# A change to a kernel

A Trainium2 kernel in Tile for eight cores. Each change is traced through the code before it is run; then its result is given, and at the end why.

## The inputs

From the reference program:

~~~python
D_MODEL = 1024
BATCH = 1
SEQ = 1024
DEPTH = 1
HEAD_DIM = 64
N_HEADS_A = 8
N_HEADS_B = 4
N_HEADS_MEM = 4
W_A = N_HEADS_A * HEAD_DIM
W_B = N_HEADS_B * HEAD_DIM
W_M = N_HEADS_MEM * HEAD_DIM
MIX_WIDTH = W_A + W_B + W_M
DILATED_PATTERNS = ((128, 1), (512, 4), (2048, 16))
N_IDX_HEADS = 8
IDX_DIM = 64
TOPK_MAX = 256
N_MEM = 256
Q_BLOCK = 128
RMS_EPS = 1e-6
SPLIT_SIZES = (W_A, W_A, W_A, W_B, HEAD_DIM, HEAD_DIM, W_M, MIX_WIDTH,
               N_IDX_HEADS * IDX_DIM, IDX_DIM, N_IDX_HEADS)
IN_COLS = W_A * 3 + W_B + 2 * HEAD_DIM + W_M + MIX_WIDTH + N_IDX_HEADS * IDX_DIM + IDX_DIM + N_IDX_HEADS
kernel_name = "hybrid_dilated_dsa_memory_block"
_drawn_inputs = setup_float32
def setup_float32(seed: int = 0) -> dict:
    key = jax.random.key(0)
    ks = jax.random.split(key, 8)
    f32 = jnp.float32
    x = jax.random.normal(ks[0], (BATCH, SEQ, D_MODEL), f32)
    mem = jax.random.normal(ks[1], (BATCH, N_MEM, D_MODEL), f32)
    g_in = 1.0 + 0.01 * jax.random.normal(ks[2], (DEPTH, D_MODEL), f32)
    g_mem = 1.0 + 0.01 * jax.random.normal(ks[3], (DEPTH, D_MODEL), f32)
    w_in = jax.random.normal(ks[4], (DEPTH, D_MODEL, IN_COLS), f32) * (D_MODEL ** -0.5)
    w_mem_kv = jax.random.normal(ks[5], (DEPTH, D_MODEL, 2 * W_M), f32) * (D_MODEL ** -0.5)
    w_out = jax.random.normal(ks[6], (DEPTH, MIX_WIDTH, D_MODEL), f32) * (MIX_WIDTH ** -0.5)
    g_final = 1.0 + 0.01 * jax.random.normal(ks[7], (D_MODEL,), f32)
    return {"x": x, "mem": mem, "g_in": g_in, "g_mem": g_mem, "w_in": w_in,
            "w_mem_kv": w_mem_kv, "w_out": w_out, "g_final": g_final}
def setup_float32(seed=0):
    import zlib
    import numpy as np
    out = dict(_drawn_inputs(seed))
    spreads = {}
    factors = {'g_in': 4.214, 'g_mem': 8.0, 'g_final': 5.722}
    for name, (base, spread) in spreads.items():
        noise = np.random.default_rng([zlib.crc32(name.encode()), seed]).standard_normal(out[name].shape)
        drawn = base * np.exp(spread * noise) if base else spread * noise
        out[name] = __import__('jax').numpy.asarray(drawn.astype(out[name].dtype))
    for name, factor in factors.items():
        out[name] = (out[name] * factor).astype(out[name].dtype)
    return out
def setup_inputs():
    return {k: jnp.asarray(v).astype(jnp.bfloat16) for k, v in setup_float32(0).items()}
~~~

## The kernel

This version passes the check below. Lines that stand in the diff are not repeated here, as marked.

~~~python
# ... lines 1 to 3 stand in the diff
from concourse.replica_groups import get_cc_xor_peer_info
BF = mybir.dt.bfloat16
FH = mybir.dt.float16
F32 = mybir.dt.float32
AF = mybir.ActivationFunctionType
OP = mybir.AluOpType
AX = mybir.AxisListType
GROUPS = [list(range(8))]
T = 1024
NIT = 7
NEG = -60000.0
def input_shard_spec():
    ax = ("core_a", "core_b", "hbm")
    return {"x": (None, ax, None), "mem": (None, ax, None)}
def _toeplitz():
    q = np.arange(128)[:, None]
    u = np.arange(1024)[None, :]
    d = q - u + 896
    m = ((d >= 0) & (d <= 128)).astype(int) + ((d >= 0) & (d <= 512) & (d % 4 == 0)) + ((d >= 0) & (d % 16 == 0))
    return np.where(m > 0, np.log(np.maximum(m, 1)), NEG).astype(np.float16)
def kernel(tc, ins, outs):
    nc = tc.nc
    x, mem, w, wkv, wo = ins["x"][0], ins["mem"][0], ins["w_in"][0], ins["w_mem_kv"][0], ins["w_out"][0]
    gin, gmem, gfin = ins["g_in"], ins["g_mem"], ins["g_final"]
    pid = nc.sync.partition_id()
    c_id = nc.inline_tensor(np.eye(128, dtype=np.float16), name="c_id")
    c_T = nc.inline_tensor(_toeplitz(), name="c_T")
    kr = np.stack([np.ones(T), np.arange(T)]).astype(np.float16)
    c_kr = nc.inline_tensor(kr, name="c_kr")
    qb = np.zeros((2, 4, 128), np.float16)
    for h in range(4):
        qb[1, h] = 2.0 ** (-2 * (h + 1))
    c_qb = nc.inline_tensor(qb, name="c_qb")
    qa = np.zeros((8, 2, T), np.float16)
    for h in range(8):
        qa[h, 1] = 2.0 ** (-(h + 1))
# ... lines 40 to 52 stand in the diff
        def small(shape=(128, 512), dt=F32):
            return psm.tile(list(shape), dt, name="small")
        def mm(out, lhsT, rhs, start, stop):
            nc.tensor.matmul(out, lhsT=lhsT, rhs=rhs, start=start, stop=stop)
        def after(load, inst):
# ... lines 58 to 111 stand in the diff
            nc.vector.tensor_tensor_reduce(out=junk[:, 512:1024], in0=src[:, 512:1024], in1=src[:, 512:1024], scale=1.0,
                                           scalar=1024 * 1e-6, op0=OP.mult, op1=OP.add, accum_out=ss[:, 1:2])
            ms = sb.tile([n, 1], F32, name=name + "_ms")
# ... lines 115 to 123 stand in the diff
                pt = small((128, 4, n), FH)
# ... lines 125 to 157 stand in the diff
        wIs = sb.tile([128, 8], F32, name="wIs")
        nc.vector.tensor_copy(wIs[:], ps[:, 0:8])
        diag = sb.tile([128, 8, 128], FH, name="diag")
        for h in range(8):
# ... lines 162 to 243 stand in the diff
        for k in range(8):
# ... lines 245 to 369 stand in the diff
        nc.vector.tensor_scalar(out=msy[:], in0=ssy[:, 0:1], scalar1=ssy[:, 1:2], scalar2=1.0 / 1024, op0=OP.add, op1=OP.mult)
# ... lines 371 to 395 stand in the diff
~~~

## The check

Each version is built for the chip and then run in the instruction-level simulator with its race detector on. The run must end, and the outputs must be finite and agree with the reference within bounds. A version can fail by a data race, a semaphore race, a deadlock, NaN or inf, wrong values, a read of memory that it has not written, or a refusal by the build. The simulator fills memory that was never written with NaN and refuses most reads of bytes that still belong to an earlier tile. Tile gives a tile its slot at its first write; tiles of one tag take their slots in the order in which the code first writes them, while other ready work may be reordered; a deadlock over slots is found when the kernel is built.

## Change 1, to the kernel above

~~~diff
--- before.py
+++ after.py
@@ -1,3 +1,4 @@
+from contextlib import ExitStack
 import numpy as np
 import concourse.bass as bass
 from concourse import mybir
@@ -40,13 +41,15 @@
     c_qa = nc.inline_tensor(qa, name="c_qa")
     tk = (np.arange(8)[:, None] * 128 + np.arange(128)[None]).astype(np.float32)[:, :, None]
     c_tok = nc.inline_tensor(tk, name="c_tok")
-    w3 = np.broadcast_to((3.0 ** -(np.arange(NIT) + 1.0))[None], (128, NIT)).astype(np.float32)
-    c_w3 = nc.inline_tensor(np.ascontiguousarray(np.concatenate([w3, 2 * w3, np.broadcast_to(np.arange(8.0)[None], (128, 8))], 1).astype(np.float32)), name="c_w3")
+    w3 = 3.0 ** -(np.arange(NIT + 1) + 1.0)
+    tab = np.concatenate([w3[:NIT], w3[1:] - w3[:NIT], 2 * w3[1:] - w3[:NIT], [2 * w3[0]], np.arange(8.0)])
+    c_w3 = nc.inline_tensor(np.tile(tab[None], (128, 1)).astype(np.float32), name="c_w3")
     with (
         tc.sbuf_pool(name="sb", bufs=1) as sb,
         tc.sbuf_pool(name="wk", bufs=3) as wk,
-        tc.psum_pool(name="pbig", bufs=3) as pbig,
-        tc.psum_pool(name="psm", bufs=2) as psm,
+        tc.psum_pool(name="pbig", bufs=2) as pbig,
+        tc.psum_pool(name="psm", bufs=4) as psm,
+        ExitStack() as es,
     ):
         def big(dt=F32):
             return pbig.tile([128, 1024], dt, name="big")
@@ -58,54 +61,66 @@
             tc.add_manual_dep(load.ins, inst.ins.name,
                               mybir.DependencyInfo(mybir.DependencyClass.Sync, mybir.DependencyReason.DATA),
                               reason="later load")
+        ET = mybir.EngineType
         wr = w.rearrange("(k p) c -> p k c", p=128)
         xo = sb.tile([128, 1024], BF, name="xo")
-        nc.sync.dma_start(out=xo[:], in_=x)
         ident = sb.tile([128, 128], FH, name="ident")
-        nc.sync.dma_start(out=ident[:], in_=c_id[:])
         g16 = sb.tile([16, 128], BF, name="g16")
-        nc.sync.dma_start(out=g16[0:8, :], in_=gin[0].rearrange("(k p) -> k p", p=128))
-        nc.sync.dma_start(out=g16[8:16, :], in_=gmem[0].rearrange("(k p) -> k p", p=128))
         wI = sb.tile([128, 8, 584], BF, name="wI")
-        nc.sync.dma_start(out=wI[:], in_=wr[:, :, 3200:3784])
         mo = sb.tile([32, 1024], BF, name="mo")
-        nc.sync.dma_start(out=mo[:], in_=mem)
         tok = sb.tile([128, 1], F32, name="tok")
-        nc.sync.dma_start(out=tok[:], in_=c_tok[bass.ds(pid, 1), :, :].rearrange("a p b -> (a p) b"))
-        w3t = sb.tile([128, 2 * NIT + 8], F32, name="w3t")
-        nc.sync.dma_start(out=w3t[:], in_=c_w3[:])
+        w3t = sb.tile([128, 3 * NIT + 9], F32, name="w3t")
+        wB = sb.tile([128, 8, 384], BF, name="wB")
         wA = sb.tile([128, 8, 4, 64], BF, name="wA")
-        for i, off in enumerate((0, 512, 1024, 2176)):
-            nc.sync.dma_start(out=wA[:, :, i, :], in_=wr[:, :, bass.ds(pid * 64 + off, 64)])
+        wM = sb.tile([128, 8, 256], BF, name="wM")
+        wKV = sb.tile([128, 8, 512], BF, name="wKV")
+        tmask = sb.tile([128, 1024], FH, name="tmask")
+        wG = sb.tile([128, 8, 512], BF, name="wG")
+        woT = sb.tile([128, 8, 1024], BF, name="woT")
+        gf = sb.tile([128, 1024], BF, name="gf")
         kA = sb.tile([66, 1024], FH, name="kA")
         kB = sb.tile([66, 1024], FH, name="kB")
         qA = sb.tile([66, 1024], FH, name="qA")
         qB = sb.tile([66, 4, 128], FH, name="qB")
-        nc.sync.dma_start(out=kA[64:66, :], in_=c_kr[:])
-        nc.sync.dma_start(out=kB[64:66, :], in_=c_kr[:])
-        nc.sync.dma_start(out=qA[64:66, :], in_=c_qa[bass.ds(pid, 1), :, :].rearrange("a p b -> (a p) b"))
-        nc.sync.dma_start(out=qB[64:66, :, :], in_=c_qb[:])
+        recv1 = sb.tile([128, 8, 128], FH, name="recv1")
+        hAll = sb.tile([128, 8, 8, 128], FH, name="hAll")
+        recv3 = sb.tile([128, 8, 322], FH, name="recv3")
+        rA = sb.tile([128, 8, 64], FH, name="rA")
+        yall = [sb.tile([128, 8, 256], BF, name=f"yall{c}") for c in range(4)]
+        es.enter_context(tc.manual_schedule(engines={ET.PE, ET.Activation, ET.DVE, ET.Pool, ET.SP}))
+        cc = es.enter_context(tc.collective(
+            replica_groups=GROUPS, sems=8,
+            shared_outs=[recv1[:], hAll[:], recv3[:], rA[:]] + [t[:] for t in yall]))
+        sem = cc.sems
+        ld = nc.sync.dma_start
+        ld(out=xo[:], in_=x)
+        ld(out=ident[:], in_=c_id[:])
+        ld(out=g16[0:8, :], in_=gin[0].rearrange("(k p) -> k p", p=128))
+        ld(out=g16[8:16, :], in_=gmem[0].rearrange("(k p) -> k p", p=128))
+        ld(out=wI[:], in_=wr[:, :, 3200:3784])
+        ld(out=tok[:], in_=c_tok[bass.ds(pid, 1), :, :].rearrange("a p b -> (a p) b"))
+        ld(out=w3t[:], in_=c_w3[:])
+        ld(out=mo[:], in_=mem)
+        ld(out=wB[:], in_=wr[:, :, 1536:1920])
+        ld(out=kA[64:66, :], in_=c_kr[:])
+        ld(out=kB[64:66, :], in_=c_kr[:])
+        ld(out=qA[64:66, :], in_=c_qa[bass.ds(pid, 1), :, :].rearrange("a p b -> (a p) b"))
+        ld(out=qB[64:66, :, :], in_=c_qb[:])
         nhalf = sb.tile([128, 1], F32, name="nhalf")
         nc.gpsimd.memset(nhalf[:], -0.5)
         io = sb.tile([128, 1024], F32, name="io")
         nc.gpsimd.iota(io[:], pattern=[[1, 1024]], base=0, channel_multiplier=0, allow_small_or_imprecise_dtypes=True)
-        qM = sb.tile([65, 4, 128], FH, name="qM")
-        nc.gpsimd.memset(qM[64:65, :, :], 0.0)
-        kM = sb.tile([65, 4, 256], FH, name="kM")
-        nc.gpsimd.memset(kM[64:65, :, :], 1.0)
         vA = sb.tile([128, 8, 65], FH, name="vA")
         nc.gpsimd.memset(vA[:, :, 64:65], 2.0)
-        vB = sb.tile([128, 8, 65], FH, name="vB")
-        nc.gpsimd.memset(vB[:, :, 64:65], 2.0)
-        vM = sb.tile([128, 8, 65], FH, name="vM")
-        nc.gpsimd.memset(vM[:, :, 64:65], 2.0)
-        yall = sb.tile([128, 8, 1024], BF, name="yall")
-        nc.gpsimd.memset(yall[:], 0.0)
+        vM = sb.tile([128, 4, 2, 65], FH, name="vM")
+        nc.gpsimd.memset(vM[:, :, :, 64:65], 2.0)
+        send3 = sb.tile([128, 322], FH, name="send3")
+        nc.gpsimd.memset(send3[64:128, 0:128], 0.0)
+        nc.gpsimd.memset(send3[:, 192:194], 2.0)
         gp = small()
         mm(gp[:, 0:16], g16[:], ident[0:16, 0:16], True, True)
         g32 = sb.tile([128, 2, 8], F32, name="g32")
-        nc.vector.tensor_copy(g32[:].rearrange("p a b -> p (a b)"), gp[:, 0:16])
-        def norm_T(src, n, gsel, name):
+        def norm_stats(src, n, name):
             junk = sb.tile([n, 1024], BF, name=name + "_j")
             ss = sb.tile([n, 2], F32, name=name + "_ss")
             nc.scalar.activation(junk[:, 0:512], src[:, 0:512], AF.Square, accum_out=ss[:, 0:1])
@@ -115,9 +130,11 @@
             nc.vector.tensor_scalar(out=ms[:], in0=ss[:, 0:1], scalar1=ss[:, 1:2], scalar2=1.0 / 1024, op0=OP.add, op1=OP.mult)
             r = sb.tile([n, 1], F32, name=name + "_r")
             nc.gpsimd.tensor_tensor(out=r[:], in0=ms[:], in1=nhalf[0:n, :], op=OP.pow)
+            return r
+        def norm_T(src, r, n, gsel, name):
             xn = sb.tile([n, 1024], FH, name=name + "_xn")
             hT = sb.tile([128, 8, n], FH, name=name + "_hT")
-            last = None
+            pts = []
             for half in range(2):
                 hs = slice(half * 512, half * 512 + 512)
                 nc.vector.tensor_scalar(out=xn[:, hs], in0=src[:, hs], scalar1=r[:, 0:1], scalar2=None, op0=OP.mult)
@@ -125,33 +142,31 @@
                 for k in range(4):
                     kk = half * 4 + k
                     nc.tensor.transpose(pt[:, k, :], xn[:, kk * 128:(kk + 1) * 128], ident[0:n, 0:n])
-                last = nc.vector.tensor_tensor(
-                    out=hT[:, half * 4:half * 4 + 4, :], in0=pt[:],
-                    in1=g32[:, gsel, half * 4:half * 4 + 4].unsqueeze(2).to_broadcast([128, 4, n]), op=OP.mult)
-            return hT, last
-        hT, _ = norm_T(xo, 128, 0, "x")
+                pts.append(pt)
+            nc.vector.tensor_tensor(out=hT[:, 0:4, :], in0=pts[0][:],
+                                    in1=g32[:, gsel, 0:4].unsqueeze(2).to_broadcast([128, 4, n]), op=OP.mult)
+            for k in range(4):
+                nc.scalar.activation(hT[:, 4 + k, :], pts[1][:, k, :], AF.Copy, scale=g32[:, gsel, 4 + k:5 + k])
+            return hT
+        rx = norm_stats(xo, 128, "x")
+        nc.vector.tensor_copy(g32[:].rearrange("p a b -> p (a b)"), gp[:, 0:16])
+        hT = norm_T(xo, rx, 128, 0, "x")
         send1 = sb.tile([128, 128], FH, name="send1")
         ps = small()
         for k in range(8):
             mm(ps[0:64, 0:128], wI[:, k, 512:576], hT[:, k, :], k == 0, k == 7)
         nc.scalar.copy(send1[0:64, :], ps[0:64, 0:128])
         ev = nc.vector.tensor_copy(send1[64:128, :], ps[0:64, 0:128])
-        recv1 = sb.tile([128, 8, 128], FH, name="recv1")
-        with tc.collective(replica_groups=GROUPS, shared_outs=[recv1[:]], sems=1) as cc:
-            (s1,) = cc.sems
-            inc = cc.remote_dma_broadcast_einops(recv1[:], send1[:], remote_sem=s1, repeat="R p f -> S p R f")
-            cc.wait_inc(s1, inc, acquire=[recv1[:]])
-        hAll = sb.tile([128, 8, 8, 128], FH, name="hAll")
-        with tc.collective(replica_groups=GROUPS, shared_outs=[hAll[:]], sems=1) as cc:
-            (s2,) = cc.sems
-            inc = cc.remote_dma_broadcast_einops(hAll[:], hT[:], remote_sem=s2, repeat="R p k f -> S p R k f")
-            cc.wait_inc(s2, inc, acquire=[hAll[:]])
+        inc = cc.remote_dma_broadcast_einops(recv1[:], send1[:], remote_sem=sem[0], repeat="R p f -> S p R f")
+        cc.wait_inc(sem[0], inc, acquire=[recv1[:]])
+        inc = cc.remote_dma_broadcast_einops(hAll[:], hT[:], remote_sem=sem[1], repeat="R p k f -> S p R k f")
+        cc.wait_inc(sem[1], inc, acquire=[hAll[:]])
         qI = sb.tile([128, 4, 128], FH, name="qI")
         for t in range(4):
             ps = small()
             for k in range(8):
                 mm(ps[:, 0:128], wI[:, k, t * 128:(t + 1) * 128], hT[:, k, :], k == 0, k == 7)
-            nc.scalar.activation(qI[:, t, :], ps[:, 0:128], AF.Copy, scale=0.125)
+            evq = nc.scalar.activation(qI[:, t, :], ps[:, 0:128], AF.Copy, scale=0.125)
         ps = small()
         for k in range(8):
             mm(ps[:, 0:8], hT[:, k, :], wI[:, k, 576:584], k == 0, k == 7)
@@ -162,82 +177,16 @@
             nc.vector.tensor_scalar(out=diag[:, h, :], in0=ident[:], scalar1=wIs[:, h:h + 1], scalar2=None, op0=OP.mult)
         caus = sb.tile([128, 1024], F32, name="caus")
         nc.vector.tensor_scalar(out=caus[:], in0=io[:], scalar1=tok[:, 0:1], scalar2=-1e30, op0=OP.is_gt, op1=OP.mult)
-        wB = sb.tile([128, 8, 640], BF, name="wB")
-        d = nc.sync.dma_start(out=wB[:], in_=wr[:, :, 1536:2176])
-        after(d, ev)
-        wkvr = wkv.rearrange("(k p) c -> p k c", p=128)
-        wKV = sb.tile([128, 8, 512], BF, name="wKV")
-        after(nc.sync.dma_start(out=wKV[:], in_=wkvr), ev)
-        tmask = sb.tile([128, 1024], FH, name="tmask")
-        after(nc.sync.dma_start(out=tmask[:], in_=c_T[:]), ev)
-        wG = sb.tile([128, 8, 512], BF, name="wG")
-        after(nc.sync.dma_start(out=wG[:], in_=wr[:, :, 2688:3200]), ev)
-        woT = sb.tile([128, 8, 1024], BF, name="woT")
-        after(nc.sync.dma_start(out=woT[:], in_=wo.rearrange("(k p) c -> p k c", p=128)), ev)
-        gf = sb.tile([128, 1024], BF, name="gf")
-        after(nc.sync.dma_start(out=gf[:], in_=gfin[:].unsqueeze(0).to_broadcast([128, 1024])), ev)
-        score = big()
-        for h in range(8):
-            lg = big()
-            po = (h % 2) * 64
-            for c in range(2):
-                mm(lg[:, c * 512:(c + 1) * 512], qI[po:po + 64, h // 2, :], recv1[po:po + 64, c * 4:(c + 1) * 4, :], True, True)
-            rl = wk.tile([128, 1024], FH, name="rl")
-            if h % 2 == 0:
-                nc.scalar.activation(rl[:], lg[:], AF.Relu)
-            else:
-                nc.vector.tensor_scalar(out=rl[:], in0=lg[:], scalar1=0.0, scalar2=None, op0=OP.max)
-            for c in range(2):
-                mm(score[:, c * 512:(c + 1) * 512], diag[:, h, :], rl[:, c * 512:(c + 1) * 512], h == 0, h == 7)
-        amax = sb.tile([128, 1], F32, name="amax")
-        nc.vector.tensor_reduce(out=amax[:], in_=score[:], axis=AX.X, op=OP.max, apply_absolute_value=True)
-        W = sb.tile([128, 2], F32, name="W")
-        nc.vector.tensor_scalar(out=W[:, 0:1], in0=amax[:], scalar1=2.002, scalar2=1e-20, op0=OP.mult, op1=OP.add)
-        nc.vector.tensor_scalar(out=W[:, 1:2], in0=W[:, 0:1], scalar1=0.5, scalar2=None, op0=OP.mult)
-        ssb = sb.tile([128, 1024], F32, name="ssb")
-        nc.vector.scalar_tensor_tensor(out=ssb[:], in0=score[:], scalar=W[:, 1:2], in1=caus[:], op0=OP.add, op1=OP.add)
-        wt = sb.tile([128, 2 * NIT], F32, name="wt")
-        nc.vector.tensor_scalar(out=wt[:], in0=w3t[:, 0:2 * NIT], scalar1=W[:, 0:1], scalar2=None, op0=OP.mult)
-        lo = wk.tile([128, 1], F32, name="lo")
-        nc.vector.memset(lo[:], 0.0)
-        jd = sb.tile([128, 1024], BF, name="jd")
-        ja = sb.tile([128, 1024], BF, name="ja")
-        for i in range(NIT):
-            p1 = wk.tile([128, 1], F32, name="p1")
-            np2 = wk.tile([128, 1], F32, name="np2")
-            nc.vector.scalar_tensor_tensor(out=np2[:], in0=lo[:], scalar=-1.0, in1=wt[:, NIT + i:NIT + i + 1], op0=OP.mult, op1=OP.subtract)
-            nc.vector.tensor_tensor(out=p1[:], in0=lo[:], in1=wt[:, i:i + 1], op=OP.add)
-            c2 = wk.tile([128, 1], F32, name="c2")
-            nc.scalar.activation(ja[:], ssb[:], AF.Sign, bias=np2[:, 0:1], scale=1.0, accum_out=c2[:])
-            c1 = wk.tile([128, 1], F32, name="c1")
-            nc.vector.tensor_scalar(out=jd[:], in0=ssb[:], scalar1=p1[:, 0:1], scalar2=None, op0=OP.is_ge, op1=OP.add, accum_out=c1[:])
-            a1 = wk.tile([128, 1], F32, name="a1")
-            nc.vector.scalar_tensor_tensor(out=a1[:], in0=c1[:], scalar=255.5, in1=wt[:, i:i + 1], op0=OP.is_ge, op1=OP.mult)
-            a2 = wk.tile([128, 1], F32, name="a2")
-            nc.vector.scalar_tensor_tensor(out=a2[:], in0=c2[:], scalar=-512.5, in1=wt[:, i:i + 1], op0=OP.is_ge, op1=OP.mult)
-            lo2 = wk.tile([128, 1], F32, name="lo")
-            nc.vector.scalar_tensor_tensor(out=lo2[:], in0=a1[:], scalar=a2[:, 0:1], in1=lo[:], op0=OP.add, op1=OP.add)
-            lo = lo2
-        hi = sb.tile([128, 1], F32, name="hi")
-        nc.vector.tensor_tensor(out=hi[:], in0=lo[:], in1=wt[:, NIT - 1:NIT], op=OP.add)
-        below = sb.tile([128, 1024], F32, name="below")
-        nlow = sb.tile([128, 1], F32, name="nlow")
-        nhi = sb.tile([128, 1], F32, name="nhi")
-        nc.vector.tensor_scalar(out=nhi[:], in0=hi[:], scalar1=-1.0, scalar2=None, op0=OP.mult)
-        nc.scalar.activation(ja[:], ssb[:], AF.Sign, bias=nhi[:, 0:1], scale=1.0, accum_out=nlow[:])
-        nc.vector.scalar_tensor_tensor(out=below[:], in0=ssb[:], scalar=hi[:, 0:1], in1=ssb[:], op0=OP.is_lt, op1=OP.mult)
-        top = sb.tile([128, 8], F32, name="top")
-        nc.vector.max(out=top[:], in_=below[:])
-        rk = sb.tile([128, 1], F32, name="rk")
-        nc.vector.tensor_scalar(out=rk[:], in0=nlow[:], scalar1=-0.5, scalar2=-256.0 - 1.0, op0=OP.mult, op1=OP.add)
-        oh = sb.tile([128, 8], F32, name="oh")
-        th = sb.tile([128, 1], F32, name="th")
-        nc.vector.scalar_tensor_tensor(out=oh[:], in0=w3t[:, 2 * NIT:2 * NIT + 8], scalar=rk[:, 0:1], in1=top[:], op0=OP.is_equal, op1=OP.mult, accum_out=th[:])
-        nc.vector.tensor_tensor(out=th[:], in0=th[:], in1=lo[:], op=OP.max)
-        sel = sb.tile([128, 1024], FH, name="sel")
-        nc.vector.tensor_scalar(out=sel[:], in0=ssb[:], scalar1=th[:, 0:1], scalar2=NEG, op0=OP.is_lt, op1=OP.mult)
-        send3 = sb.tile([128, 320], FH, name="send3")
-        nc.gpsimd.memset(send3[64:128, 192:320], 0.0)
+        first = ld(out=wKV[:], in_=wkv.rearrange("(k p) c -> p k c", p=128))
+        after(first, evq)
+        for i, off in enumerate((0, 512, 1024, 2176)):
+            ld(out=wA[:, :, i, :], in_=wr[:, :, bass.ds(pid * 64 + off, 64)])
+        ld(out=wG[:], in_=wr[:, :, 2688:3200])
+        ld(out=wM[:], in_=wr[:, :, 1920:2176])
+        ld(out=tmask[:], in_=c_T[:])
+        ld(out=woT[:], in_=wo.rearrange("(k p) c -> p k c", p=128))
+        ld(out=gf[:], in_=gfin[:].unsqueeze(0).to_broadcast([128, 1024]))
+        rm = norm_stats(mo, 32, "m")
         ps = small()
         for k in range(8):
             mm(ps[0:64, 0:128], wB[:, k, 256:320], hT[:, k, :], k == 0, k == 7)
@@ -245,125 +194,253 @@
             mm(ps[:, 128:192], hT[:, k, :], wB[:, k, 320:384], k == 0, k == 7)
         nc.scalar.copy(send3[0:64, 0:128], ps[0:64, 0:128])
         nc.scalar.copy(send3[:, 128:192], ps[:, 128:192])
-        mT, _ = norm_T(mo, 32, 1, "m")
+        ps = small()
+        for t in range(2):
+            for k in range(8):
+                mm(ps[:, t * 128:(t + 1) * 128], wB[:, k, t * 128:(t + 1) * 128], hT[:, k, :], k == 0, k == 7)
+        dv = qB[0:64, :, :].rearrange("p (t a) f -> p t a f", a=2)
+        for a in range(2):
+            nc.scalar.activation(dv[:, :, a, :], ps[a * 64:a * 64 + 64, 0:256].rearrange("p (t f) -> p t f", t=2), AF.Copy, scale=0.125)
+        mT = norm_T(mo, rm, 32, 1, "m")
+        score = [small(), small()]
+        rls = {}
+        def lgt(t):
+            pr, c = t // 2, t % 2
+            lg = big()
+            for a in range(2):
+                mm(lg[:, a * 512:(a + 1) * 512], qI[a * 64:a * 64 + 64, pr, :], recv1[a * 64:a * 64 + 64, c * 4:(c + 1) * 4, :], True, True)
+            rl = wk.tile([128, 1024], FH, name="rl")
+            if t in (1, 3, 5):
+                nc.vector.tensor_scalar(out=rl[:], in0=lg[:], scalar1=0.0, scalar2=None, op0=OP.max)
+            else:
+                nc.scalar.activation(rl[:], lg[:], AF.Relu)
+            rls[t] = rl
+        def acc(t):
+            pr, c = t // 2, t % 2
+            for a in range(2):
+                h = pr * 2 + a
+                mm(score[c][:], diag[:, h, :], rls[t][:, a * 512:(a + 1) * 512], h == 0, h == 7)
+        for t in range(10):
+            if t < 8:
+                lgt(t)
+            if t >= 2:
+                acc(t - 2)
         ps = small()
         for j in range(4):
             for k in range(8):
                 mm(ps[:, j * 32:(j + 1) * 32], wKV[:, k, j * 128:(j + 1) * 128], mT[:, k, :], k == 0, k == 7)
-        for h in range(4):
-            hp = slice((h % 2) * 64, (h % 2) * 64 + 64)
-            nc.scalar.copy(send3[64:128, h * 32:(h + 1) * 32], ps[hp, (h // 2) * 32:(h // 2) * 32 + 32])
-            nc.scalar.copy(send3[0:64, 192 + h * 32:192 + (h + 1) * 32], ps[hp, 64 + (h // 2) * 32:64 + (h // 2) * 32 + 32])
-        recv3 = sb.tile([128, 8, 320], FH, name="recv3")
-        with tc.collective(replica_groups=GROUPS, shared_outs=[recv3[:]], sems=1) as cc:
-            (s3,) = cc.sems
-            inc = cc.remote_dma_broadcast_einops(recv3[:], send3[:], remote_sem=s3, repeat="R p f -> S p R f")
-            cc.wait_inc(s3, inc, acquire=[recv3[:]])
-        for (dst, off) in ((qB, 0), (qM, 384)):
-            ps = small()
-            for t in range(2):
-                for k in range(8):
-                    mm(ps[:, t * 128:(t + 1) * 128], wB[:, k, off + t * 128:off + (t + 1) * 128], hT[:, k, :], k == 0, k == 7)
-            dv = dst[0:64, :, :].rearrange("p (t a) f -> p t a f", a=2)
-            for a in range(2):
-                nc.scalar.activation(dv[:, :, a, :], ps[a * 64:a * 64 + 64, 0:256].rearrange("p (t f) -> p t f", t=2), AF.Copy, scale=0.125)
-        def silu2(dst, src, n):
-            t1 = wk.tile([128, 512], FH, name="th1")
-            nc.scalar.activation(t1[:, 0:n], src, AF.Tanh, scale=0.5)
-            nc.vector.scalar_tensor_tensor(out=dst, in0=t1[:, 0:n], scalar=1.0, in1=src, op0=OP.add, op1=OP.mult)
+        nc.scalar.copy(send3[:, 194:322], ps[:, 0:128])
+        inc = cc.remote_dma_broadcast_einops(recv3[:], send3[:], remote_sem=sem[2], repeat="R p f -> S p R f")
+        cc.wait_inc(sem[2], inc, acquire=[recv3[:]])
+        am = sb.tile([128, 2], F32, name="am")
+        for c in range(2):
+            nc.vector.tensor_reduce(out=am[:, c:c + 1], in_=score[c][:], axis=AX.X, op=OP.max, apply_absolute_value=True)
+        W = sb.tile([128, 1], F32, name="W")
+        nc.vector.tensor_scalar(out=W[:], in0=am[:, 0:1], scalar1=am[:, 1:2], scalar2=1.001, op0=OP.max, op1=OP.mult)
+        ssb = sb.tile([128, 1024], F32, name="ssb")
+        wt = sb.tile([128, 3 * NIT + 1], F32, name="wt")
+        nc.vector.tensor_scalar(out=wt[:], in0=w3t[:, 0:3 * NIT + 1], scalar1=W[:, 0:1], scalar2=2.0, op0=OP.mult, op1=OP.mult)
+        for c in range(2):
+            cs = slice(c * 512, (c + 1) * 512)
+            nc.vector.scalar_tensor_tensor(out=ssb[:, cs], in0=score[c][:], scalar=W[:, 0:1], in1=caus[:, cs], op0=OP.add, op1=OP.add)
+        gA = sb.tile([128, 8, 64], FH, name="gA")
         gs = sb.tile([128, 512], FH, name="gs")
-        ps = small()
-        for k in range(8):
-            mm(ps[:], hT[:, k, :], wG[:, k, :], k == 0, k == 7)
-        silu2(gs[:], ps[:], 512)
-        nc.gpsimd.tensor_copy(kB[0:64, :].rearrange("p (r f) -> p r f", r=8), recv3[0:64, :, 0:128])
-        nc.gpsimd.tensor_copy(vB[:, :, 0:64], recv3[:, :, 128:192])
-        vMT = sb.tile([64, 4, 256], FH, name="vMT")
-        nc.scalar.copy(kM[0:64, :, :].rearrange("p h (r f) -> p h r f", r=8), recv3[64:128, :, 0:128].rearrange("p r (h f) -> p h r f", h=4))
-        nc.gpsimd.tensor_copy(vMT[:].rearrange("p h (r f) -> p h r f", r=8), recv3[0:64, :, 192:320].rearrange("p r (h f) -> p h r f", h=4))
-        pt = small((128, 8, 64), FH)
-        for h in range(4):
-            for b in range(2):
-                nc.tensor.transpose(pt[:, h * 2 + b, :], vMT[:, h, b * 128:(b + 1) * 128], ident[0:64, 0:64])
-        nc.scalar.copy(vM[:, :, 0:64], pt[:])
-        gA = sb.tile([128, 8, 64], FH, name="gA")
+        qM = sb.tile([128, 2, 128], FH, name="qM")
+        vMT = sb.tile([128, 2, 256], FH, name="vMT")
         wqk = wA[:].rearrange("p k a c -> p k (a c)")
-        for c in range(2):
+        def f_qk(c):
             ps = small()
             for k in range(8):
                 mm(ps[:], wqk[:, k, 0:128], hAll[:, c * 4:(c + 1) * 4, k, :], k == 0, k == 7)
             nc.scalar.activation(qA[0:64, c * 512:(c + 1) * 512], ps[0:64, :], AF.Copy, scale=0.125)
             nc.scalar.copy(kA[0:64, c * 512:(c + 1) * 512], ps[64:128, :])
-        for c in range(2):
+        def f_v(c):
             ps = small((128, 4, 128))
             for b in range(4):
                 for k in range(8):
                     mm(ps[:, b, :], hAll[:, c * 4 + b, k, :], wqk[:, k, 128:256], k == 0, k == 7)
+            t1 = wk.tile([128, 4, 64], FH, name="th2")
             nc.scalar.copy(vA[:, c * 4:(c + 1) * 4, 0:64], ps[:, :, 0:64])
-            t1 = wk.tile([128, 4, 64], FH, name="th2")
             nc.scalar.activation(t1[:], ps[:, :, 64:128], AF.Tanh, scale=0.5)
-            nc.vector.scalar_tensor_tensor(out=gA[:, c * 4:(c + 1) * 4, :], in0=t1[:], scalar=1.0, in1=ps[:, :, 64:128], op0=OP.add, op1=OP.mult)
-        def unit(q, kk, K, nb, v, mask, gate, dst):
-            n = nb * 128
+            return lambda: nc.vector.scalar_tensor_tensor(out=gA[:, c * 4:(c + 1) * 4, :], in0=t1[:], scalar=1.0, in1=ps[:, :, 64:128], op0=OP.add, op1=OP.mult)
+        def f_gate():
+            ps = small()
+            for k in range(8):
+                mm(ps[:], hT[:, k, :], wG[:, k, :], k == 0, k == 7)
+            t1 = wk.tile([128, 512], FH, name="th1")
+            nc.scalar.activation(t1[:], ps[:], AF.Tanh, scale=0.5)
+            return lambda: nc.vector.scalar_tensor_tensor(out=gs[:], in0=t1[:], scalar=1.0, in1=ps[:], op0=OP.add, op1=OP.mult)
+        def f_m():
+            ps = small()
+            for t in range(2):
+                for k in range(8):
+                    mm(ps[:, t * 128:(t + 1) * 128], wM[:, k, t * 128:(t + 1) * 128], hT[:, k, :], k == 0, k == 7)
+            nc.scalar.activation(qM[:].rearrange("p t f -> p (t f)"), ps[:, 0:256], AF.Copy, scale=0.125)
+            nc.gpsimd.tensor_copy(kB[0:64, :].rearrange("p (r f) -> p r f", r=8), recv3[0:64, :, 0:128])
+            nc.gpsimd.tensor_copy(vMT[:].rearrange("p t (r f) -> p t r f", r=8), recv3[:, :, 258:322].rearrange("p r (t f) -> p t r f", t=2))
+            pt = small((128, 4, 128), FH)
+            for t in range(2):
+                for b in range(2):
+                    nc.tensor.transpose(pt[:, t * 2 + b, :], vMT[:, t, b * 128:(b + 1) * 128], ident[:])
+            for b in range(2):
+                nc.scalar.copy(vM[:, :, b, 0:64].rearrange("p (t a) f -> p t a f", a=2),
+                               pt[:, :, :].rearrange("p (t b) (a f) -> p t b a f", b=2, a=2)[:, :, b])
+        oBM = sb.tile([128, 512], FH, name="oBM")
+        oA = sb.tile([128, 8, 64], FH, name="oA")
+        seq = [("A", i) for i in range(8)] + [("M", 0)] + [("B", i) for i in range(4)]
+        st = {}
+        def u_S(j):
+            kind, i = seq[j]
             S = big()
-            for c0 in range(0, n, 512):
-                c1 = min(n, c0 + 512)
-                mm(S[:, c0:c1], q[0:K], kk[0:K, c0:c1], True, True)
-            nm = wk.tile([128, 1], FH, name="nm")
-            if mask is not None:
-                mx = wk.tile([128, 1], F32, name="mx")
-                junk = wk.tile([128, 1024], BF, name="ju")
-                nc.vector.tensor_tensor_reduce(out=junk[:, 0:n], in0=S[:, 0:n], in1=mask, scale=1.0, scalar=-3e38,
-                                               op0=OP.add, op1=OP.max, accum_out=mx[:])
-                nc.vector.tensor_scalar(out=nm[:], in0=mx[:], scalar1=-1.0, scalar2=None, op0=OP.mult)
+            P = wk.tile([128, 1024], FH, name="P")
+            if kind == "M":
+                for h in range(4):
+                    hp = slice((h % 2) * 64, (h % 2) * 64 + 64)
+                    co = 194 + (h // 2) * 32
+                    mm(S[:, (h // 2) * 256 + (h % 2) * 512:(h // 2) * 256 + (h % 2) * 512 + 256], qM[hp, h // 2, :], recv3[hp, :, co:co + 32], True, True)
+                nm = wk.tile([128, 4], F32, name="nm4")
+                nc.vector.tensor_reduce(out=nm[:], in_=S[:].rearrange("p (h m) -> p h m", h=4), axis=AX.X, op=OP.max, negate=True)
+                for s in range(4):
+                    nc.scalar.activation(P[:, s * 256:(s + 1) * 256], S[:, s * 256:(s + 1) * 256], AF.Exp, bias=nm[:, s:s + 1], scale=1.0)
+                nb = 8
             else:
-                with nc.allow_low_precision(reason="softmax shift"):
-                    nc.vector.tensor_reduce(out=nm[:], in_=S[:, 0:n], axis=AX.X, op=OP.max, negate=True)
-            row = small()
-            mm(row[64:65, 0:128], nm[:, 0:1], ident[:], True, True)
-            nc.scalar.copy(q[64:65], row[64:65, 0:128])
-            ST = big()
+                if kind == "A":
+                    q, kk, nb, mask = qA[:, i * 128:(i + 1) * 128], kA, i + 1, tmask[:, 1024 - (i + 1) * 128:1024]
+                else:
+                    q, kk, nb, mask = qB[:, i, :], kB, 8, sel[:]
+                n = nb * 128
+                for c0 in range(0, n, 512):
+                    c1 = min(n, c0 + 512)
+                    mm(S[:, c0:c1], q, kk[:, c0:c1], True, True)
+                nm = wk.tile([128, 1], F32, name="nm")
+                sm = wk.tile([128, 1024], F32, name="sm")
+                nc.vector.tensor_tensor_reduce(out=sm[:, 0:n], in0=S[:, 0:n], in1=mask, scale=-1.0, scalar=3e38,
+                                               op0=OP.add, op1=OP.min, accum_out=nm[:])
+                nc.scalar.activation(P[:, 0:n], sm[:, 0:n], AF.Exp, bias=nm[:, 0:1], scale=-1.0)
+            st[j] = (P, nb)
+        def u_T(j):
+            P, nb = st[j]
+            pt = small((128, 8, 128), FH)
             for b in range(nb):
-                mm(ST[:, b * 128:(b + 1) * 128], kk[0:K, b * 128:(b + 1) * 128], q[0:K], True, mask is None)
-                if mask is not None:
-                    mm(ST[:, b * 128:(b + 1) * 128], mask[:, b * 128:(b + 1) * 128], ident[:], False, True)
-            P = wk.tile([128, 1024], FH, name="P")
-            nc.scalar.activation(P[:, 0:n], ST[:, 0:n], AF.Exp)
-            O = small()
-            for b in range(nb):
-                mm(O[:, 0:65], P[:, b * 128:(b + 1) * 128], v[:, b, :], b == 0, b == nb - 1)
-            rl = wk.tile([128, 1], F32, name="rl_")
-            nc.vector.reciprocal(rl[:], O[:, 64:65])
-            nc.vector.scalar_tensor_tensor(out=dst, in0=O[:, 0:64], scalar=rl[:, 0:1], in1=gate, op0=OP.mult, op1=OP.mult)
-        oBM = sb.tile([128, 512], FH, name="oBM")
-        for h in range(4):
-            unit(qB[:, h, :], kB, 66, 8, vB, sel[:], gs[:, h * 64:(h + 1) * 64], oBM[:, h * 64:(h + 1) * 64])
-        for h in range(4):
-            hs = slice(256 + h * 64, 256 + (h + 1) * 64)
-            unit(qM[:, h, :], kM[:, h, :], 65, 2, vM[:, 2 * h:2 * h + 2, :], None, gs[:, hs], oBM[:, hs])
-        oA = sb.tile([128, 8, 64], FH, name="oA")
-        for i in range(8):
-            n = (i + 1) * 128
-            unit(qA[:, i * 128:(i + 1) * 128], kA, 66, i + 1, vA, tmask[:, 1024 - n:1024], gA[:, i, :], oA[:, i, :])
-        rA = sb.tile([128, 8, 64], FH, name="rA")
-        with tc.collective(replica_groups=GROUPS, shared_outs=[rA[:]], sems=1) as cc:
-            (s4,) = cc.sems
-            inc = cc.remote_dma_broadcast_einops(rA[:], oA[:], remote_sem=s4, rearrange="R p S f -> S p R f")
-            cc.wait_inc(s4, inc, acquire=[rA[:]])
+                nc.tensor.transpose(pt[:, b, :], P[:, b * 128:(b + 1) * 128], ident[:])
+            PT = wk.tile([128, 8, 128], FH, name="PT")
+            nc.scalar.copy(PT[:, 0:nb, :], pt[:, 0:nb, :])
+            st[j] = (PT, nb)
+        Os = {}
+        def u_PV(j):
+            kind, i = seq[j]
+            PT, nb = st[j]
+            if kind == "M" or i % 4 == 0:
+                O = small((128, 4, 65))
+                Os[0] = O
+            O = Os[0]
+            if kind == "M":
+                for s in range(4):
+                    h = (s % 2) * 2 + s // 2
+                    for b in range(2):
+                        mm(O[:, h, :], PT[:, s * 2 + b, :], vM[:, h, b, :], b == 0, b == 1)
+            else:
+                for b in range(nb):
+                    v = vA[:, b, :] if kind == "A" else recv3[:, b, 128:193]
+                    mm(O[:, i % 4, :], PT[:, b, :], v, b == 0, b == nb - 1)
+            if kind == "M" or i % 4 == 3:
+                if kind == "A":
+                    gate, dst = gA[:, i - 3:i + 1, :], oA[:, i - 3:i + 1, :]
+                else:
+                    o = 256 if kind == "M" else 0
+                    gate = gs[:, o:o + 256].rearrange("p (h f) -> p h f", h=4)
+                    dst = oBM[:, o:o + 256].rearrange("p (h f) -> p h f", h=4)
+                rl = wk.tile([128, 4, 1], F32, name="rl_")
+                nc.vector.reciprocal(rl[:], O[:, :, 64:65])
+                on = wk.tile([128, 4, 64], FH, name="on")
+                nc.vector.tensor_tensor(out=on[:], in0=O[:, :, 0:64], in1=rl[:].to_broadcast([128, 4, 64]), op=OP.mult)
+                nc.vector.tensor_tensor(out=dst, in0=on[:], in1=gate, op=OP.mult)
+        def step(j):
+            if j < len(seq):
+                u_S(j)
+            if 0 <= j - 1 < len(seq):
+                u_T(j - 1)
+            if 0 <= j - 2 < len(seq):
+                u_PV(j - 2)
+        jd = sb.tile([128, 1024], BF, name="jd")
+        ja = sb.tile([128, 1024], BF, name="ja")
+        p1, p2 = wt[:, 0:1], wt[:, 3 * NIT:3 * NIT + 1]
+        fill = [lambda: f_qk(0), lambda: f_qk(1), lambda: f_v(0), lambda: f_v(1), f_gate, f_m]
+        lo = None
+        for i in range(NIT):
+            c2 = wk.tile([128, 1], F32, name="c2")
+            nc.scalar.activation(ja[:], ssb[:], AF.Sign, bias=p2, scale=-1.0, accum_out=c2[:])
+            c1 = wk.tile([128, 1], F32, name="c1")
+            nc.vector.tensor_scalar(out=jd[:], in0=ssb[:], scalar1=p1, scalar2=None, op0=OP.is_ge, op1=OP.add, accum_out=c1[:])
+            late = fill[i]() if i < len(fill) else None
+            wi = wt[:, i:i + 1]
+            q1 = wk.tile([128, 1], F32, name="q1")
+            q2 = wk.tile([128, 1], F32, name="q2")
+            if i < NIT - 1:
+                nc.vector.tensor_tensor(out=q2[:], in0=p1, in1=wt[:, 2 * NIT + i:2 * NIT + i + 1], op=OP.add)
+                nc.vector.tensor_tensor(out=q1[:], in0=p1, in1=wt[:, NIT + i:NIT + i + 1], op=OP.add)
+            else:
+                nc.vector.tensor_tensor(out=q1[:], in0=p1, in1=wi, op=OP.subtract)
+                nc.vector.tensor_copy(q2[:], p1)
+            a1 = wk.tile([128, 1], F32, name="a1")
+            nc.vector.tensor_scalar(out=a1[:], in0=c1[:], scalar1=255.5, scalar2=wi, op0=OP.is_ge, op1=OP.mult)
+            a2 = wk.tile([128, 1], F32, name="a2")
+            nc.vector.tensor_scalar(out=a2[:], in0=c2[:], scalar1=512.5, scalar2=wi, op0=OP.is_le, op1=OP.mult)
+            n1 = wk.tile([128, 1], F32, name="n1")
+            n2 = wk.tile([128, 1], F32, name="n2")
+            nc.vector.scalar_tensor_tensor(out=n2[:], in0=a1[:], scalar=a2[:, 0:1], in1=q2[:], op0=OP.add, op1=OP.add)
+            nc.vector.scalar_tensor_tensor(out=n1[:], in0=a1[:], scalar=a2[:, 0:1], in1=q1[:], op0=OP.add, op1=OP.add)
+            p1, p2 = n1[:, 0:1], n2[:, 0:1]
+            if late is not None:
+                late()
+        lo, hi = p1, p2
+        below = sb.tile([128, 1024], F32, name="below")
+        nlt = sb.tile([128, 1], F32, name="nlt")
+        nc.scalar.activation(ja[:], ssb[:], AF.Sign, bias=hi, scale=-1.0, accum_out=nlt[:])
+        nc.vector.scalar_tensor_tensor(out=below[:], in0=ssb[:], scalar=hi, in1=ssb[:], op0=OP.is_lt, op1=OP.mult)
+        step(0)
+        step(1)
+        top = sb.tile([128, 8], F32, name="top")
+        nc.vector.max(out=top[:], in_=below[:])
+        rk = sb.tile([128, 1], F32, name="rk")
+        nc.vector.tensor_scalar(out=rk[:], in0=nlt[:], scalar1=0.5, scalar2=-257.0, op0=OP.mult, op1=OP.add)
+        oh = sb.tile([128, 8], F32, name="oh")
+        th = sb.tile([128, 1], F32, name="th")
+        nc.vector.scalar_tensor_tensor(out=oh[:], in0=w3t[:, 3 * NIT + 1:3 * NIT + 9], scalar=rk[:, 0:1], in1=top[:], op0=OP.is_equal, op1=OP.mult, accum_out=th[:])
+        nc.vector.tensor_tensor(out=th[:], in0=th[:], in1=lo, op=OP.max)
+        sel = sb.tile([128, 1024], FH, name="sel")
+        nc.vector.tensor_scalar(out=sel[:], in0=ssb[:], scalar1=th[:, 0:1], scalar2=NEG, op0=OP.is_lt, op1=OP.mult)
+        for j in range(2, 10):
+            step(j)
+        inc = cc.remote_dma_broadcast_einops(rA[:], oA[:], remote_sem=sem[3], rearrange="R p S f -> S p R f")
+        cc.wait_inc(sem[3], inc, acquire=[rA[:]])
+        for j in range(10, 13):
+            step(j)
         oT = sb.tile([128, 8, 128], FH, name="oT")
-        rAf = rA[:].rearrange("p r f -> p (r f)")
-        for (src, base) in ((rAf, 0), (oBM[:], 4)):
-            pt = small((128, 4, 128), FH)
-            for j in range(4):
+        y = big()
+        def tr(dst, src, n):
+            pt = small((128, n, 128), FH)
+            for j in range(n):
                 nc.tensor.transpose(pt[:, j, :], src[:, j * 128:(j + 1) * 128], ident[:])
-            nc.vector.tensor_copy(oT[:, base:base + 4, :], pt[:])
-        y = big()
+            nc.scalar.copy(dst, pt[:])
+        for c in range(2):
+            mm(y[:, c * 512:(c + 1) * 512], ident[:], xo[:, c * 512:(c + 1) * 512], True, False)
+        step(13)
+        tr(oT[:, 6:8, :], oBM[:, 256:512], 2)
+        tr(oT[:, 0:4, :], rA[:].rearrange("p r f -> p (r f)"), 4)
+        for j in (6, 7):
+            for c in range(2):
+                mm(y[:, c * 512:(c + 1) * 512], oT[:, j, :], woT[:, j, c * 512:(c + 1) * 512], False, False)
+        step(14)
+        for j in (0, 1, 2, 3):
+            for c in range(2):
+                mm(y[:, c * 512:(c + 1) * 512], oT[:, j, :], woT[:, j, c * 512:(c + 1) * 512], False, False)
+        tr(oT[:, 4:6, :], oBM[:, 0:256], 2)
         ssy = sb.tile([128, 2], F32, name="ssy")
         jy = sb.tile([128, 1024], BF, name="jy")
         for c in range(2):
             cs = slice(c * 512, (c + 1) * 512)
-            mm(y[:, cs], ident[:], xo[:, cs], True, False)
-            for j in (6, 7, 0, 1, 2, 3, 4, 5):
+            for j in (4, 5):
                 mm(y[:, cs], oT[:, j, :], woT[:, j, cs], False, j == 5)
             nc.scalar.activation(jy[:, cs], y[:, cs], AF.Square, accum_out=ssy[:, c:c + 1])
         msy = sb.tile([128, 1], F32, name="msy")
@@ -371,25 +448,27 @@
         nc.vector.tensor_scalar(out=msy[:], in0=msy[:], scalar1=1e-6, scalar2=None, op0=OP.add)
         ry = sb.tile([128, 1], F32, name="ry")
         nc.gpsimd.tensor_tensor(out=ry[:], in0=msy[:], in1=nhalf[:], op=OP.pow)
-        yo = sb.tile([128, 1024], BF, name="yo")
-        for c in range(2):
-            cs = slice(c * 512, (c + 1) * 512)
-            nc.vector.scalar_tensor_tensor(out=yo[:, cs], in0=y[:, cs], scalar=ry[:, 0:1], in1=gf[:, cs], op0=OP.mult, op1=OP.mult)
-        with tc.collective(replica_groups=GROUPS, shared_outs=[yall[:]], sems=1) as cc:
-            (s5,) = cc.sems
-            for arm in tc.SwitchCoreId([mybir.EngineType.Pool], n=128):
-                rank = arm.logical % 8
-                base = arm.logical - rank
-                if rank:
-                    peer = get_cc_xor_peer_info(arm.logical, rank, node_id_4=arm.node_id_4)
-                    cc.remote_dma(yall[:, rank, :], yo[:], remote_sem=s5, pid=peer.peer_pid,
+        yo = [sb.tile([128, 256], BF, name=f"yo{c}") for c in range(4)]
+        for c in range(4):
+            cs = slice(c * 256, (c + 1) * 256)
+            nc.vector.scalar_tensor_tensor(out=yo[c][:], in0=y[:, cs], scalar=ry[:, 0:1], in1=gf[:, cs], op0=OP.mult, op1=OP.mult)
+        for arm in tc.SwitchCoreId([ET.Pool], n=128):
+            rank = arm.logical % 8
+            base = arm.logical - rank
+            if rank:
+                peer = get_cc_xor_peer_info(arm.logical, rank, node_id_4=arm.node_id_4)
+                for c in range(4):
+                    cc.remote_dma(yall[c][:, rank, :], yo[c][:], remote_sem=sem[4 + c], pid=peer.peer_pid,
                                   routing_id=peer.peer_routing_id, dma_engine_mask=peer.peer_dma_mask)
-                else:
-                    cc.wait_entry_barrier(synchronizes=[yall[:]])
-                    tot = 0
-                    for r in range(1, 8):
-                        tot += bin(get_cc_xor_peer_info(base + r, r, node_id_4=arm.node_id_4).peer_dma_mask).count("1")
-                    cc.wait_inc(s5, tot, acquire=[yall[:]])
+            else:
+                cc.wait_entry_barrier(synchronizes=[t[:] for t in yall])
+                tot = 0
+                for r in range(1, 8):
+                    tot += bin(get_cc_xor_peer_info(base + r, r, node_id_4=arm.node_id_4).peer_dma_mask).count("1")
+                for c in range(4):
+                    cc.wait_inc(sem[4 + c], tot, acquire=[yall[c][:]])
         ov = outs[0][0].rearrange("(r p) c -> p r c", p=128)
-        nc.sync.dma_start(out=ov[:, 0, :], in_=yo[:])
-        nc.sync.dma_start(out=ov[:, 1:8, :], in_=yall[:, 1:8, :])
+        for c in range(4):
+            ld(out=ov[:, 0, c * 256:(c + 1) * 256], in_=yo[c][:])
+        for c in range(4):
+            ld(out=ov[:, 1:8, c * 256:(c + 1) * 256], in_=yall[c][:, 1:8, :])
~~~

### Trace

1. Hunks in diff order.
   - Import of `ExitStack`.
   - New `tab` for `c_w3`. `pbig` goes 3→2 and `psm` 2→4.
   - Tiles are declared early. `manual_schedule` plus one collective with `sems=8`, holding `recv1`, `hAll`, `recv3`, `rA` and four `yall` tiles. The `yall` memset is removed, and so are `qM`, `kM` and `vB`.
   - `norm_T` is split, with its second half evacuated by ACT.
   - Later loads go after `evq`. `score` becomes two `small` tiles, and `send3` is 322 wide.
   - The search is rewritten, with fillers inside it. Attention is a three-stage pipeline through `u_S`, `u_T`, `u_PV`.
   - The `y` accumulation is interleaved. The final gather is in four column chunks.

2. PSUM: a `big` of 1024 fp32 is two banks, so 2×2+4×1=8 banks, all of PSUM. `small((128, 8, 128), FH)` is 2048 bytes, one bank. It fits.

3. SBUF, in bytes per partition. The early tiles through `yall` come to about 113.4K. `io` through `caus` brings it to 138.5K. `ssb` through `yo` brings it to 164.7K. `wk` holds 3×(rl 2048, th1 1024, th2 512, P 2048, sm 4096, PT 2048, on 1024)=38400. Small tiles add under 2K. About 205K stands against about 212,800 usable, so there is room.

4. Table: 7+7+7+1+8=30 columns, and `w3t` has `3 * NIT + 9`=30. `p2` starts at column 21 (`2 * w3[0]`), and the ranks 0..7 are read at 22:30. The indices agree.

5. Search, with w_i = 2W·3^-(i+1).
   - Trip 0: p1=w0 and p2=2w0. `c2` sums Sign(p2−s)=1024−2g, and `is_le 512.5` means g≥256.
   - Next p1 = p1+(w1−w0)+a1+a2 = lo'+w1, and p2 = p1+2w1−w0+a = lo'+2w1.
   - Trip 3 has the same form, from columns 10 and 17.
   - Trip 6: `q1`=p1−w6 gives lo, and `q2`=p1 gives lo+w6=hi.
   - `rk`=0.5(1024−2g)−257=255−g, equal to the old expression. The values hold.

6. Does `score` stall the `small` slots? Its two tiles are first written by `acc(0)` and `acc(1)` at t=2 and t=3, after both `norm_T` transposes of `mT`. Only the key/value `ps` follows before DVE reads the scores. At most three of four slots are live. For `rl` (3 buffers), `lgt(3)` takes the slot of `rls[0]`, whose last reader `acc(0)` was issued at t=2. No cycle.

7. Attention slots: step 1 writes pt0; step 2 pt1 and O; step 3 pt2; step 4 pt3; step 5 pt4, and then `u_PV(3)` finishes O, which DVE reads there. Even with rotating slots, pt5 takes O's bank only in step 6. Step 9 runs `u_PV(7)`, so `oA` is full before the rA send. Step 10 finishes M and step 14 finishes B3. `tr(oT[:, 6:8, :]...)` follows the former and `tr(oT[:, 4:6, :]...)` the latter. `y` takes a `big` slot after step 12, the last `u_S`.

8. Do shared banks lose partial sums? In O each `i % 4` group closes before the next begins; a new start clears bits and leaves data, as the Trainium skill's PSUM page states. The `y` banks get one start each, by `ident` with `xo`, and no other group. For row tiles, `lgt` puts a=0 and a=1 in different banks. In M, h=0,2 go to bank 0 and h=1,3 to bank 1, at (h//2)·256+(h%2)·512. The slot s maps back by `h = (s % 2) * 2 + s // 2`. The collision case is avoided.

9. `send3` coverage: rows 0:64 of 0:128 by ACT, rows 64:128 by memset, 128:192 by ACT, 192:194 set to 2.0, 194:322 by ACT. B's values read `recv3[:, b, 128:193]`, whose last column is 2.0. M's keys sit at 194 and 226, and its values at 258:322, matching j=0..3. Every byte has a writer.

10. Softmax: `sm` is meant to be −(S+mask), its minimum is −max, and Exp with scale −1 and bias `nm` gives exp(S+mask−max). This takes `scale` to multiply the combined result; the Trainium skill does not say. Row 64 of `qA` and `qB` is now the loaded zero and row 65 is the slope, so the bias stays. `nm` is fp32.

11. Collective order: each core sends `recv1`, then `hAll`, then `recv3`, then `rA`, each before its own wait, so no circular wait shows. Semaphores 0..3 and 4..7 are each used for one transfer. How the single entry barrier acts after four broadcasts rests on unseen builder code.

12. Who writes `yall` now? The removed line was `nc.gpsimd.memset(yall[:], 0.0)`, and no replacement exists. In the switch, arms with rank 1..7 run `cc.remote_dma(yall[c][:, rank, :], yo[c][:], ...)`, addressed to the peer at XOR rank, which is rank 0 of the group. Rank 3 thus writes slot 3 on core 0. Only the rank 0 arm runs `wait_inc`.

13. The final loads stand outside the switch: `ld(out=ov[:, 1:8, c * 256:(c + 1) * 256], in_=yall[c][:, 1:8, :])`. On rank 0, slots 1..7 were filled and acquired. On rank 3 the same DMA runs, yet no core sends to rank 3's `yall`. Its 7×256 columns per chunk have no writer at all. Before the change those bytes were zeros. Now never-written SBUF, filled with NaN, is read by a DMA into an output on seven cores.

14. Could slot reuse supply data? The `sb` pool has one buffer, and each `yall{c}` name is its own slot, so nothing earlier lies there. Listing it in `shared_outs` declares it and moves no bytes in the printed lines.

15. Remaining places: `yo[c]` tiles are written once and only read afterwards. `kB` and `vMT` are filled by Pool after `wait_inc(sem[2])`, before M and B. `f_v` and `f_gate` return their DVE half, called in the same trip.

16. Weighing: arithmetic, slots and banks close. The fault met on every schedule is step 13: ranks 1..7 read `yall` that nobody wrote. It would show as an unwritten read, or as NaN in those outputs if only values are watched. The old zeros on those cores could not match the reference either, so only rank 0's output may be compared; if reads elsewhere are not policed, the version would pass. The forecast is a read of never-written memory, with that doubt kept.

Verdict before the run: it reads memory that it has not written, or goes out of bounds (chance of passing: 46 in 100).

### Result

The version read memory that it had not written, or went out of bounds.

~~~text
concourse.bass_interp.WorkerFailure: Worker process crashed during simulation: 2 (exit code 1), 3 (exit code 1), 4 (exit code 1), 6 (exit code 1), 7 (exit code 1)
Worker 2 raised RuntimeError: Attempt to read data for sbuf tensor yall0_131 (id: 29) accessed memory that's uninitialized
(The other workers' errors are in this exception's `raised`, and on stderr.)
~~~

## Trying a fix

Step 13 found this fault: `yall0_131` is the `yall0` tile, and Worker 2's read is the final output DMA. Workers 3, 4, 6 and 7 also crashed. The zeros must return before the collective is entered, so that core 0's memset precedes its peers' writes.

~~~diff
--- before.py
+++ after.py
@@ -89,4 +89,6 @@
         yall = [sb.tile([128, 8, 256], BF, name=f"yall{c}") for c in range(4)]
         es.enter_context(tc.manual_schedule(engines={ET.PE, ET.Activation, ET.DVE, ET.Pool, ET.SP}))
+        for t in yall:
+            nc.gpsimd.memset(t[:], 0.0)
         cc = es.enter_context(tc.collective(
             replica_groups=GROUPS, sems=8,
~~~

All four tiles get a local writer on every core, so the last loads read zeros on ranks 1 to 7 as before the change. The memsets precede the entry of the collective that lists the tiles, which should order core 0's zeros before the remote writes. No space is added. The remaining risk is a fault in the single collective or the rewritten arithmetic that the crash hid. Chance of passing: 80 in 100.

The patched version passed the check.

The run confirms that the patched version passes, though not on a chip. The patch cures the fault: slots 1 to 7 of all four tiles hold zeros where no peer writes them. It also zeroes slot 0, which no final load reads. The trade is four Pool memsets ahead of the collective's entry; the four-chunk gather stays. No other place needs mending.

## Why change 1 failed

The check's stated rule decides the case: memory never written may as a rule not be read. `cc.wait_inc` brings no bytes to a rank that no peer sends to. Before the change, `nc.gpsimd.memset(yall[:], 0.0)` protected the same read. As zeros pass there, those rows are likely not compared on ranks 1 to 7; a chip would likely copy stale bytes into outputs nobody uses, with rank 0 unaffected (not run).

The trace in hindsight. Steps 12 and 13 decided it, and both hold.

Step 1 is false in counting `qM` among the removed tiles. It is declared again as `sb.tile([128, 2, 128], FH, name="qM")`; only its old shape and memset went.

Step 3 is false in its 138.5K for `io` through `caus`: that figure already counts the norm tiles of `mo`, which are made after `caus`. Through `caus` it is about 133.9K; the later totals hold.

Step 10 on `scale` and step 11 on the entry barrier rested on unseen builder behaviour. The patched version's pass settles both for the simulator. The failing run's message settles step 16's doubt: such reads are policed.

To carry over. When a gather sends to one rank but every rank runs the load after the switch, and a change deletes the receive buffer's memset, list the writer of each loaded slot on a rank that receives nothing.
